# Second-layer feed-forward: operand-twist pacing, a plain second pair, and interleaved final normalisation and output

A Trainium2 kernel in Tile, reviewed for correctness before it was run.

## The reference

~~~python
import math
import jax, jax.numpy as jnp
from jax import lax
import numpy as np
D_MODEL = 1024
BATCH = 1
SEQ = 1024
DEPTH = 2
N_MIXERS = 2
N_META = 16
POOL_WINDOWS = (2, 4, 8, 16)
N_POOL_GROUPS = len(POOL_WINDOWS)
POOL_GC = D_MODEL // N_POOL_GROUPS
HEAD_DIM = 64
N_HEADS = D_MODEL // (2 * HEAD_DIM)
V_DIM = 2 * HEAD_DIM
Q_BLOCK = 128
N_BUCKETS = 32
MAX_DISTANCE = 128
D_FF = ((8 * D_MODEL + 3 * 256 - 1) // (3 * 256)) * 256
N_POOL_LAYERS = (DEPTH + 1) // 2
N_ATTN_LAYERS = DEPTH // 2
RMS_EPS = 1e-6
NEG_INF = -1e30
kernel_name = "hybrid_pool_diffattn_swiglu"
def rms_norm(x, g):
    xf = x.astype(jnp.float32)
    y = xf * lax.rsqrt(jnp.mean(xf * xf, axis=-1, keepdims=True) + RMS_EPS)
    return (y * g.astype(jnp.float32)).astype(x.dtype)
def pool_mixer(h, w_groups, scale):
    B, L, D = h.shape
    hf = h.astype(jnp.float32)
    c0 = jnp.concatenate([jnp.zeros((B, 1, D), jnp.float32), jnp.cumsum(hf, axis=1)], axis=1)
    t = jnp.arange(L)
    outs = []
    for g, w in enumerate(POOL_WINDOWS):
        sl = slice(g * POOL_GC, (g + 1) * POOL_GC)
        cg = c0[:, :, sl]
        lead = jnp.concatenate([jnp.zeros((B, w - 1, POOL_GC), jnp.float32), cg[:, : L + 1 - w]], axis=1)
        cnt = jnp.minimum(t + 1, w).astype(jnp.float32)[None, :, None]
        pooled = (cg[:, 1:] - lead) / cnt - hf[:, :, sl]
        outs.append(pooled.astype(h.dtype) @ w_groups[g])
    return jnp.concatenate(outs, axis=-1) * scale
def t5_causal_bucket(rel):
    n = jnp.maximum(rel, 0)
    max_exact = N_BUCKETS // 2
    nf = jnp.maximum(n, max_exact).astype(jnp.float32)
    large = max_exact + (jnp.log(nf / max_exact) / math.log(MAX_DISTANCE / max_exact)
                         * (N_BUCKETS - max_exact)).astype(jnp.int32)
    large = jnp.minimum(large, N_BUCKETS - 1)
    return jnp.where(n < max_exact, n, large)
def diff_attention(h, w_qkv, w_o, lq1, lk1, lq2, lk2, subln_g, rel_bias, lambda_init):
    B, L, D = h.shape
    Lp = ((L + Q_BLOCK - 1) // Q_BLOCK) * Q_BLOCK
    pad = ((0, 0), (0, Lp - L), (0, 0))
    qkv = h @ w_qkv
    q, k, v = jnp.split(qkv, 3, axis=-1)
    q = jnp.pad(q, pad).reshape(B, Lp, N_HEADS, 2, HEAD_DIM).transpose(0, 2, 3, 1, 4)
    k = jnp.pad(k, pad).reshape(B, Lp, N_HEADS, 2, HEAD_DIM).transpose(0, 2, 3, 1, 4)
    v = jnp.pad(v, pad).reshape(B, Lp, N_HEADS, V_DIM).transpose(0, 2, 1, 3).astype(jnp.float32)
    lam = (jnp.exp(jnp.sum(lq1.astype(jnp.float32) * lk1.astype(jnp.float32)))
           - jnp.exp(jnp.sum(lq2.astype(jnp.float32) * lk2.astype(jnp.float32))) + lambda_init)
    scale = 1.0 / math.sqrt(HEAD_DIM)
    kpos = jnp.arange(Lp)
    def block(i):
        q0 = i * Q_BLOCK
        qb = lax.dynamic_slice_in_dim(q, q0, Q_BLOCK, axis=3)
        rel = (q0 + jnp.arange(Q_BLOCK))[:, None] - kpos[None, :]
        bias = rel_bias[t5_causal_bucket(rel)].astype(jnp.float32).transpose(2, 0, 1)
        s = jnp.einsum('bhmqd,bhmkd->bhmqk', qb, k).astype(jnp.float32) * scale + bias[None, :, None]
        s = jnp.where(rel >= 0, s, NEG_INF)
        p = jax.nn.softmax(s, axis=-1)
        a = p[:, :, 0] - lam * p[:, :, 1]
        return jnp.einsum('bhqk,bhkv->bhqv', a, v)
    o = lax.map(block, jnp.arange(Lp // Q_BLOCK))
    o = o.transpose(1, 0, 3, 2, 4).reshape(B, Lp, N_HEADS, V_DIM)[:, :L]
    o = rms_norm(o, subln_g) * (1.0 - lambda_init)
    return o.reshape(B, L, D).astype(h.dtype) @ w_o
def swiglu(h, w_gate, w_up, w_down):
    return (jax.nn.silu(h @ w_gate) * (h @ w_up)) @ w_down
def setup_inputs(seed: int = 0) -> dict:
    key = jax.random.key(seed)
    ks = jax.random.split(key, 20)
    f32 = jnp.float32
    nrm = lambda k, s, sc: jax.random.normal(k, s, f32) * sc
    D, F = D_MODEL, D_FF
    return {
        "x": nrm(ks[0], (BATCH, SEQ, D), 1.0),
        "meta_tokens": nrm(ks[1], (N_META, D), 1.0),
        "rel_bias": nrm(ks[2], (N_BUCKETS, N_HEADS), 0.5),
        "mix_norm_g": 1.0 + nrm(ks[3], (DEPTH, D), 0.05),
        "ffn_norm_g": 1.0 + nrm(ks[4], (DEPTH, D), 0.05),
        "pool_w": nrm(ks[5], (N_POOL_LAYERS, N_POOL_GROUPS, POOL_GC, POOL_GC), POOL_GC ** -0.5),
        "pool_scale": 1.0 + nrm(ks[6], (N_POOL_LAYERS, D), 0.1),
        "attn_w_qkv": nrm(ks[7], (N_ATTN_LAYERS, D, 3 * D), D ** -0.5),
        "attn_w_o": nrm(ks[8], (N_ATTN_LAYERS, D, D), D ** -0.5),
        "lambda_q1": nrm(ks[9], (N_ATTN_LAYERS, HEAD_DIM), 0.1),
        "lambda_k1": nrm(ks[10], (N_ATTN_LAYERS, HEAD_DIM), 0.1),
        "lambda_q2": nrm(ks[11], (N_ATTN_LAYERS, HEAD_DIM), 0.1),
        "lambda_k2": nrm(ks[12], (N_ATTN_LAYERS, HEAD_DIM), 0.1),
        "subln_g": 1.0 + nrm(ks[13], (N_ATTN_LAYERS, V_DIM), 0.05),
        "ffn_w_gate": nrm(ks[14], (DEPTH, D, F), D ** -0.5),
        "ffn_w_up": nrm(ks[15], (DEPTH, D, F), D ** -0.5),
        "ffn_w_down": nrm(ks[16], (DEPTH, F, D), F ** -0.5),
        "final_norm_g": 1.0 + nrm(ks[17], (D,), 0.05),
    }
def reference(x, meta_tokens, rel_bias, mix_norm_g, ffn_norm_g, pool_w, pool_scale,
              attn_w_qkv, attn_w_o, lambda_q1, lambda_k1, lambda_q2, lambda_k2, subln_g,
              ffn_w_gate, ffn_w_up, ffn_w_down, final_norm_g):
    B = x.shape[0]
    meta = jnp.broadcast_to(meta_tokens.astype(x.dtype)[None], (B, N_META, D_MODEL))
    h = jnp.concatenate([meta, x], axis=1)
    for i in range(DEPTH):
        hn = rms_norm(h, mix_norm_g[i])
        j = i // N_MIXERS
        if i % N_MIXERS == 0:
            h = h + pool_mixer(hn, pool_w[j], pool_scale[j])
        else:
            lambda_init = 0.8 - 0.6 * math.exp(-0.3 * i)
            h = h + diff_attention(hn, attn_w_qkv[j], attn_w_o[j], lambda_q1[j], lambda_k1[j],
                                   lambda_q2[j], lambda_k2[j], subln_g[j], rel_bias, lambda_init)
        h = h + swiglu(rms_norm(h, ffn_norm_g[i]), ffn_w_gate[i], ffn_w_up[i], ffn_w_down[i])
    h = rms_norm(h, final_norm_g)
    return h[:, N_META:]
_drawn_inputs = setup_inputs
def setup_inputs(seed=0):
    import zlib
    import numpy as np
    out = dict(_drawn_inputs(seed))
    spreads = {}
    factors = {}
    for name, (base, spread) in spreads.items():
        noise = np.random.default_rng([zlib.crc32(name.encode()), seed]).standard_normal(out[name].shape)
        drawn = base * np.exp(spread * noise) if base else spread * noise
        out[name] = __import__('jax').numpy.asarray(drawn.astype(out[name].dtype))
    for name, factor in factors.items():
        out[name] = (out[name] * factor).astype(out[name].dtype)
    return out
~~~

## The kernel before

This version passed the check below.

Parts that the change does not touch are left out, as marked.

~~~python
import math
from contextlib import ExitStack, nullcontext
import numpy as np
import concourse.bass as bass
import concourse.tile as tile
from concourse import mybir
F32 = mybir.dt.float32
F32R = mybir.dt.float32r
AF = mybir.ActivationFunctionType
ALU = mybir.AluOpType
AX = mybir.AxisListType
P = 128
D = 1024
KT = D // P
N_META = 16
SEQ = 1024
L = SEQ + N_META
F = 2816
FT = F // P
NH = 8
HD = 64
WC = (348, 348, 344)
C0 = (0, 348, 696)
NCH = 3
WMAX = 348
XW = 384
HALO = 16
BANDW = P + HALO
ZPAD = 164
NWARM = 12
HOLD = 5
START = "s0 s2 m0 s4 t1 m1 h1 g00 q0 s6 l1 t0 q1 g01 m2 h0 m3 o p1 a0 q2 q3 a1 a2 l0 p0 t2 n g10 g11 x h2 r l2 p2"
FINLAG = (0, 14, 7)
LASTPOOL = 3
PAIRS = {1: 0, 3: 2, 5: 4, 7: 6}
OUTS = ({0: 0, 2: 1, 4: 3, 6: 5, 7: 7}, PAIRS, PAIRS)
JOB = 6
NPRE = 3
EARLY = 4
HALF = 512
OFF1 = {1: 0, 2: 512, 0: 768}
W1 = {1: 512, 2: 256, 0: 256}
NT = 6
NRING = 5
PLAN = [1, 0, 1, 2, 1, 0, 2, 13]
PLANB = [4, 3, 2, 6, 0, 3, 2, 1]
# ... lines 47 to 50 left out
KB = 116
NKB = 9
NBUCK = 32
MAXDIST = 128
EPS = 1e-6
NEG = -1e30
LAMBDA_INIT = 0.8 - 0.6 * math.exp(-0.3 * 1)
BW = 240
NU = BW + P - 1
VCOLS = {"mix0": 0, "ffn0": 8, "mix1": 16, "ffn1": 24, "fin": 32, "pscale": 40, "subg": 48}
PACE = {1: (1, 0.75, 1, 1, 0.7), 2: (4, 1, 1, 1.5, 0.7)}
ORD = {getattr(mybir.EngineType, n) for n in ("PE","Activation","DVE","Pool",)}
def kblocks(n):
    return [(b, min(KB, L - b * KB)) for b in range(-(-n // KB))]
def drain(*gens):
    gens = list(gens)
    while gens:
        for g in list(gens):
            if next(g, gens) is gens:
                gens.remove(g)
def fill(gen, n):
    for _ in range(n):
        next(gen, None)
def weave(main, side):
    debt = 0.0
    for lead in side:
        debt += lead or 0.0
        while debt >= 1.0:
            next(main, None)
            debt -= 1.0
def seq(*gens):
    for g in gens:
        yield from g
class Trunk:
    def __init__(self, ctx, tc, ap):
        self.ctx, self.tc, self.nc, self.ap = ctx, tc, tc.nc, ap
        nc = self.nc
        self.const = ctx.enter_context(tc.tile_pool(name="const", bufs=1))
        self.xnp = ctx.enter_context(tc.tile_pool(name="xnp", bufs=6))
        self.wk = ctx.enter_context(ExitStack())
        self.wp = self.wk.enter_context(tc.tile_pool(name="wp", bufs=4))
        self.keep = self.wk.enter_context(tc.tile_pool(name="keep", bufs=1))
        self.tw = WMAX
        self.nd = 0
        self.psA = ctx.enter_context(tc.tile_pool(name="psA", bufs=2, space=bass.MemoryType.PSUM))
        self.psB = ctx.enter_context(tc.tile_pool(name="psB", bufs=4, space=bass.MemoryType.PSUM))
        c = self.const
        self.ident = c.tile([P, P], F32, name="ident")
        self.ones = c.tile([P, P], F32, name="ones")
        self.vec = c.tile([P, 49], F32, name="vec")
        self.eps = c.tile([P, 1], F32, name="eps")
        self.flip = c.tile([P, P], F32, name="flip")
# ... lines 103 to 105 left out
        self.pre = {0: {"w": {}}}
    def gcol(self, nm, k):
        o = VCOLS[nm] + k
        return self.vec[:, o : o + 1]
    def psb(self, nm):
        return self.psB.tile([P, 512], F32, tag="b", name=nm)
    def psa(self, nm):
        return self.psA.tile([P, 2, 512], F32, tag="a", name=nm)
    def slot(self, i, dt, nm):
        return self.keep.tile([P, 3 * WMAX], dt, tag=f"d{i}", name=nm)
    def small(self, dt, nm):
        return self.keep.tile([P, WMAX], dt, tag="ah", bufs=7, name=nm)
    def fetch_w(self, src, pool, nm, tag, raw=None):
        if raw is None:
            raw = self.wp.tile([P, D], F32, tag="raw", bufs=2, name=f"raw_{nm}")
        self.nc.sync.dma_start(raw, src)
        return raw, pool, nm, tag
    def split_w(self, raw, pool, nm, tag, eng=None, pieces=1):
        nc = self.nc
        eng = eng or nc.vector
        if pool is self.keep:
            wh, wl = (self.slot(2 * self.nd + i, F32R, f"{nm}_{s}")[:, :D] for i, s in enumerate("hl"))
            self.nd = (self.nd + 1) % 4
        else:
            wh = pool.tile([P, D], F32R, tag=f"{tag}h", name=f"{nm}_h")
            wl = pool.tile([P, D], F32R, tag=f"{tag}l", name=f"{nm}_l")
        nc.scalar.copy(wh, raw)
        step = D // pieces
        for o in range(0, D, step):
            sl = slice(o, o + step)
            eng.tensor_tensor(wl[:, sl], raw[:, sl], wh[:, sl].bitcast(F32), op=ALU.subtract)
        return wh, wl
    def load_w(self, src, pool, nm, tag, eng=None, pieces=1):
        return self.split_w(*self.fetch_w(src, pool, nm, tag), eng, pieces)
    def mm3(self, out, w, x, first, last, skip=False):
        nc = self.nc
        wh, wl = w
        xh, xl = x
        nc.tensor.matmul(out, wh, xh, start=first, stop=False, skip_group_check=skip)
        nc.tensor.matmul(out, wh, xl, start=False, stop=False, skip_group_check=skip)
        nc.tensor.matmul(out, wl, xh, start=False, stop=last, skip_group_check=skip)
    def rstd_gen(self, out, h, a, b, nm, lag=9, wide=False, ys=None):
        nc = self.nc
        w = b - a
        acc = self.tp.tile([P, self.tw], F32, tag="acc", bufs=3, name=f"acc_{nm}")
        terms = [acc]
        if ys:
            nc.scalar.activation(self.warm, next(ys)[:, 0:1].bitcast(F32), AF.Sqrt, bias=self.eps, scale=0.0)
        late = []
        for k in range(KT):
            if ys:
                next(ys)
                if late:
                    late.pop()()
            sq = self.tp.tile([P, self.tw], F32, tag="sq", bufs=4, name=f"sq_{nm}_{k}")
            nc.scalar.activation(sq[:, :w], h[:, k, a:b], AF.Square)
            if ys and k == LASTPOOL + 1:
                acc = self.tp.tile([P, self.tw], F32, tag="acc", bufs=3, name=f"acc2_{nm}")
                terms.append(acc)
                n = 0
            elif ys and k == KT - 1:
                terms.append(sq)
            elif k:
                eng = nc.vector if (ys and k > LASTPOOL) or (w > WMAX and k % 2) else nc.gpsimd
                def add(eng=eng, acc=acc, x=(acc if n else prev), sq=sq):
                    eng.tensor_tensor(acc[:, :w], x[:, :w], sq[:, :w], op=ALU.add)
                if ys and eng is nc.vector:
                    late.append(add)
                else:
# ... lines 175 to 178 left out
            prev = sq
        for _ in range(lag):
            yield
        yield from self.rstd_tail(out, terms, w, nm, wide)
    def stat_mm(self, ps, t, w, i):
        blk = [(j, min(KB, w - j)) for j in range(0, w, KB)]
        for j, (o, n) in enumerate(blk):
            c = i * len(blk) + j
            self.nc.tensor.matmul(ps[:n, c : c + 1], t[:, o : o + n], self.ones[:, 0:1], start=True, stop=True)
    def rstd_tail(self, out, terms, w, nm, wide=False, ps=None):
        nc = self.nc
        acc = terms[0]
        if wide:
            pair = self.psa(f"msr_{nm}")
        given = ps is not None
        if not given:
            ps = pair[:, 0, :] if wide else self.psb(f"ms_{nm}")
        blk = [(j, min(KB, w - j)) for j in range(0, w, KB)]
        ncol, nt = len(blk), len(terms)
        rows = min(n for _, n in blk)
        st = self.tp.tile([P, 3, 5], F32, tag="st", bufs=2, name=f"st_{nm}")
        for i, t in enumerate(terms):
            if not given:
                self.stat_mm(ps, t, w, i)
        parts = [(0, ncol, KB)] if rows == KB else [(0, ncol - 1, KB), (ncol - 1, ncol, rows)]
        for c0, c1, n in parts:
            src = ps[:n, c0:c1]
            if nt > 1:
                src = st[:n, 2, c0:c1]
                nc.vector.tensor_reduce(src, ps[:n, : nt * ncol].rearrange("p (i j) -> p j i", j=ncol)[:, c0:c1, :], op=ALU.add, axis=AX.X)
            nc.scalar.activation(st[:n, 0, c0:c1], src, AF.Sqrt, bias=self.eps[:n], scale=1.0 / D)
            nc.vector.reciprocal(st[:n, 1, c0:c1], st[:n, 0, c0:c1])
        yield
        pr = pair[:, 1, :] if wide else self.psb(f"mr_{nm}")
        for j, (o, n) in enumerate(blk):
            nc.tensor.matmul(pr[:, o : o + n], st[:n, 1, j : j + 1].to_broadcast([n, P]), self.ident[:n, :n], start=True, stop=True)
        nc.scalar.copy(acc[:, :w], pr[:, :w])
        out[nm] = acc
    def rstd(self, h, a, b, nm, lag=0):
        out = {}
        drain(self.rstd_gen(out, h, a, b, nm, lag))
        return out[nm]
    def norm_gen(self, out, h, c, a, b, g, nm, lag=9, npool=3, acc=None, wide=False, ps=None):
# ... lines 222 to 227 left out
        xh = self.xnp.tile([P, KT, XW], F32R, tag="xx", name=f"xh_{nm}")
        xl = self.xnp.tile([P, KT, XW], F32R, tag="xx", name=f"xl_{nm}")
        for k in range(KT):
            t = self.tp.tile([P, WMAX], F32, tag="xt", bufs=3, name=f"xt_{nm}_{k}")
# ... lines 232 to 236 left out
        out[c] = (xh, xl)
    def norm_split(self, h, c, a, b, g, nm, lag=9, npool=3):
        out = {}
        drain(self.norm_gen(out, h, c, a, b, g, nm, lag, npool))
        return out[c]
    def new_h(self, nm, cs=range(NCH)):
        pools = (self.keep, self.keep, self.hp2)
        return [pools[c].tile([P, KT, WMAX], F32, tag=f"h{c}", name=f"h{c}_{nm}") for c in cs]
    def open_ffn_pools(self, ctx):
        tc = self.tc
        self.fp = ctx.enter_context(tc.tile_pool(name="fp", bufs=7, reuse_waits="tile"))
        self.tp = ctx.enter_context(tc.tile_pool(name="tp", bufs=2, reuse_waits="tile"))
        self.hp2 = ctx.enter_context(tc.tile_pool(name="hp2", bufs=1, reuse_waits="tile"))
    def band_setup(self, mx, raw):
        nc = self.nc
        zero = self.tp.tile([P, WMAX], F32, tag="xt", bufs=3, name="zero")[:, :ZPAD]
        self.bt = mx.tile([P, ZPAD + 4 * (BANDW + ZPAD)], F32R, name="bt")
        self.bdl = mx.tile([P, 4, HALO], F32R, name="bdl")
# ... lines 255 to 263 left out
        for g in range(4):
            d = raw[g // 2][:, 2 * BANDW + (g % 2) * HALO : 2 * BANDW + (g % 2) * HALO + HALO]
            nm = f"bt0_{g}"
            t = self.fp.tile([P, WMAX], F32R, tag="al", name=nm) if g % 2 else self.small(F32R, nm)
# ... lines 268 to 271 left out
    def tok_tile(self, c):
        n = WC[c] + (HALO if c else 0)
        return self.xnp.tile([P, 3, D], F32, tag="xx", name=f"tr_{c}"), [min(P, n - P * j) for j in range(3)]
# ... lines 275 to 283 left out
    def tok_tools(self, c, raw, rows):
        nc = self.nc
        xh = self.xnp.tile([P, 3, D], F32R, tag="xx", name=f"th_{c}")
        xl = self.xnp.tile([P, 3, D], F32R, tag="xx", name=f"tl_{c}")
        st = [self.tp.tile([P, 3], F32, tag="tst", bufs=6, name=f"tst_{c}_{j}") for j in range(3)]
        def stat(j):
# ... lines 290 to 292 left out
            nc.vector.reciprocal(st[j][:r, 2:3], st[j][:r, 1:2])
        def hi(j, eng):
            r = rows[j]
            rs = st[j][:r, 2:3]
# ... lines 297 to 321 left out
    def pool_split(self, c, ps, ks, pp):
        nc = self.nc
        w = WC[c]
        for k in ks:
            ph = self.small(F32R, f"ph_{c}_{k}")
            nc.scalar.activation(ph[:, :w], ps[k][:, :w], AF.Copy, scale=self.gcol("mix0", k))
            pl = self.fp.tile([P, WMAX], F32R, tag="al", name=f"pl_{c}_{k}")
# ... lines 329 to 341 left out
    def start(self, mx, tok, raw_band, pw, pre, nxt, load_rest):
# ... lines 343 to 378 left out
        acc = self.tp.tile([P, WMAX], F32, tag="acc", bufs=3, name="acc_f00")
        terms = [acc]
        pp, sqs = {}, {}
        def split(*ks):
            self.pool_split(0, ps, ks, pp)
        def mixed(g):
            for m in (2 * g, 2 * g + 1):
                self.pool_out(0, m, [pp[2 * g], pp[2 * g + 1]], pw)
        def square(g):
            for m in (2 * g, 2 * g + 1):
                sq = sqs[m] = self.tp.tile([P, WMAX], F32, tag="sq", bufs=4, name=f"sq_f00_{m}")
# ... lines 390 to 411 left out
        V, S, G = nc.vector, nc.scalar, nc.gpsimd
# ... lines 413 to 432 left out
    def mix_gen(self, c, tok, pw, terms, lead, rate, given):
# ... lines 434 to 449 left out
        def square(g):
            for m in (2 * g, 2 * g + 1):
                sq = self.tp.tile([P, WMAX], F32, tag="sq", bufs=4, name=f"sq_f0{c}_{m}")
# ... lines 453 to 470 left out
    def ffn(self, l, xn, rng, done, head=None, hook=None, tailhook=None, nf=2, pre=None, begin=None, cs=range(NCH)):
# ... lines 472 to 474 left out
        def phase_a(f, c, g, u, by_k=False):
# ... lines 476 to 485 left out
            st = self.tp.tile([P, WMAX], F32, tag="silu", bufs=3, name=f"s_{l}_{f}_{c}")
# ... lines 487 to 490 left out
            al = self.fp.tile([P, WMAX], F32R, tag="al", name=f"al_{l}_{f}_{c}")
# ... lines 492 to 494 left out
        def phase_b(j, fs, c, ms=range(KT)):
# ... lines 496 to 498 left out
            for m in ms:
# ... lines 500 to 504 left out
                yield
        def load_gu(f, eng=None):
            return (
                self.load_w(ap["gate"][l * FT + f], self.wp, f"g{l}_{f}", "w", eng),
                self.load_w(ap["up"][l * FT + f], self.wp, f"u{l}_{f}", "w", eng),
            )
        def load_d(f, eng=None):
            down[f] = self.load_w(ap["down"][l * FT + f], self.keep, f"d{l}_{f}", "d", eng)
        for j, fs in enumerate(chunks):
# ... lines 514 to 559 left out
    def ring0(self, nm):
        self.nring = getattr(self, "nring", -1) + 1
        tag = ("wl", "raw", "wl")[self.nring % 3]
        if tag == "raw":
            return self.wp.tile([P, D], F32R, tag="raw", bufs=2, name=nm)
        return self.wp.tile([P, D], F32R, tag=tag, name=nm)
# ... lines 566 to 570 left out
    def raw0(self, src, nm):
        t = self.wp.tile([P, D], F32, tag="wh", name=nm)
        self.nc.sync.dma_start(t, src)
        return t
    def t0(self, nm):
# ... lines 576 to 578 left out
        return self.tp.tile([P, WMAX], F32, tag=tag, bufs=4 if tag == "sq" else 3, name=nm)
    def twist0(self, xn):
        V = self.nc.vector
# ... lines 582 to 584 left out
        T = self.T0 = {(n, hl, k): row((n - 1) * 8 + hl * 4 + k) for n in (1, 2, 3) for hl in range(2) for k in range(4)}
        for k in range(4):
            for hl in range(2):
                T[4, hl, k] = xn[1][hl][:, k, :WMAX]
        def part(j, i, k):
            return [xn[j][hl][:, 4 * i + k, :WMAX].bitcast(F32) for hl in range(2)]
        def pair(n, k):
            return [T[n, hl, k] for hl in range(2)]
        def diff(nm, a, b, op=ALU.subtract):
            d, e = self.t0(f"{nm}d"), self.t0(f"{nm}e")
            V.tensor_tensor(d, a[0], b[0], op=op)
            V.tensor_tensor(e, a[1], b[1], op=op)
            V.tensor_tensor(d, d, e, op=ALU.add)
            return d
        def more(nm, a, b, op):
            d = self.t0(f"{nm}d")
            V.tensor_tensor(d, a[0], b, op=op)
# ... lines 602 to 624 left out
    def wino0(self, p, nm, src, xn, use):
        nc, ap = self.nc, self.ap
        V, G = nc.vector, nc.gpsimd
# ... lines 628 to 636 left out
        A = {(i + 1, k + 1): raw[i][:, k * HALF : k * HALF + HALF] for i in range(2) for k in range(2)}
        w2 = WC[2]
        xw = self.psa(f"xw_{nm}0_{p}")
        X, W = (xw[:, i, :WMAX] for i in range(2))
# ... lines 641 to 660 left out
        Y = bank("y0")[:, :WMAX]
# ... lines 662 to 678 left out
        Z = bank("z0")[:, :WMAX]
# ... lines 680 to 695 left out
    def up0(self, p, xn, s, acts):
        nc = self.nc
        def use(i, j, t):
# ... lines 699 to 701 left out
            al = self.fp.tile([P, WMAX], F32R, tag="al", name=f"al0_{p}_{i}_{j}")[:, : WC[j]]
# ... lines 703 to 721 left out
    def setup_bias(self):
# ... lines 723 to 725 left out
        self.lam = c.tile([P, 1], F32, name="lam")
        self.subg = c.tile([P, 1], F32, name="subg")
        with tc.tile_pool(name="su", bufs=1) as su:
            rb = su.tile([NBUCK + 1, NH], F32, name="rb")
            oh = su.tile([NBUCK + 1, NU + 1], F32, name="oh")
# ... lines 731 to 735 left out
            vs = su.tile([NH, NU + 1], F32, name="vs")
            nc.vector.tensor_copy(vs, ps[:NH, : NU + 1])
            nc.sync.dma_start(self.vdram, vs)
            lv = su.tile([P, 4, HD], F32, name="lv")
            for i in range(4):
                nc.sync.dma_start(lv[:, i, :], ap["lam"][i : i + 1, :].to_broadcast([P, HD]))
            pr = su.tile([P, 2, HD], F32, name="pr")
            nc.vector.tensor_tensor(pr[:, 0, :], lv[:, 0, :], lv[:, 1, :], op=ALU.mult)
            nc.vector.tensor_tensor(pr[:, 1, :], lv[:, 2, :], lv[:, 3, :], op=ALU.mult)
            sm = su.tile([P, 2], F32, name="sm")
            nc.vector.tensor_reduce(sm, pr, op=ALU.add, axis=AX.X)
            ex = su.tile([P, 2], F32, name="ex")
            nc.scalar.activation(ex, sm, AF.Exp)
            nc.vector.scalar_tensor_tensor(self.lam, ex[:, 0:1], LAMBDA_INIT, ex[:, 1:2], op0=ALU.add, op1=ALU.subtract)
            nc.vector.tensor_scalar(self.subg, self.gcol("subg", 0), 1.0 - LAMBDA_INIT, None, op0=ALU.mult)
    def load_bias(self, h, s):
        raw = self.small(F32, f"braw_{h}")[:, :BW]
# ... lines 753 to 759 left out
    def attn_prep(self, h):
        s = self.pre.pop(h, {"w": {}})
        pl = self.ap_pool
        def new(i, n):
            nm = f"qk{i}_{h}"
            t = pl.tile([P, L], F32R, tag=f"qk{i}", name=nm) if h % 2 else self.slot(i, F32R, nm)
# ... lines 766 to 771 left out
        v = self.keep.tile([P, KT, WMAX], F32R, tag=f"h{c}", name=f"vhl_{h}").rearrange("p k n -> p (k n)")
        s["vhl"] = v[:KB, : NKB * 2 * P].rearrange("p (b n) -> p b n", n=2 * P)
        return s
    def proj_w(self, h, s, wi):
        if wi not in s["w"]:
            s["w"][wi] = self.load_w(self.ap["wqkv"][wi * NH + h], self.wp, f"w{wi}_{h}", "w", self.nc.gpsimd if h else None, 4)
    def proj_step(self, h, s, xn, step):
        nc, ap = self.nc, self.ap
        wi, c = divmod(step, NCH)
        wt = s["w"][wi]
        if c == 1 and wi < 2:
            self.proj_w(h, s, wi + 1)
        a = N_META if (wi == 0 and c == 0) else 0
        b = WC[c]
        xh, xl = xn[c]
        ps = self.psb(f"pj_{h}_{wi}_{c}")
        for k in range(KT):
            ww = [t[:, k * P : k * P + P] for t in wt]
# ... lines 790 to 793 left out
        half = [slice(HD * m, HD * m + HD) for m in range(2)]
        if wi == 0:
            o -= N_META
            sc = HD ** -0.5
            for m in range(2):
                own, oth = half[m], half[1 - m]
                q = s["qs", m]
                nc.scalar.activation(q[own, o : o + w], ps[own, :w], AF.Copy, scale=sc)
                nc.vector.scalar_tensor_tensor(q[oth, o : o + w], ps[own, :w], sc, q[own, o : o + w].bitcast(F32), op0=ALU.mult, op1=ALU.subtract)
        elif wi == 1:
            for m in range(2):
                own, oth = half[m], half[1 - m]
# ... lines 806 to 840 left out
    def scores(self, h, s, i):
# ... lines 842 to 875 left out
        st6 = self.sp.tile([P, 6], F32, tag="st6", name=f"st6_{h}_{i}")
        negm, ssum, rs = (st6[:, 2 * z : 2 * z + 2] for z in range(3))
        E = [None, None]
# ... lines 879 to 882 left out
        for m in (1, 0):
# ... lines 884 to 888 left out
            if k0:
                nm2 = self.sp.tile([P, 2], F32, tag="nm2", bufs=2, name=f"nm2_{h}_{m}")
# ... lines 891 to 897 left out
            if k0:
                s2 = self.sp.tile([P, 1], F32, tag="s2", bufs=2, name=f"s2_{h}_{m}")
# ... lines 900 to 912 left out
    def flip_a(self, h, i, a):
# ... lines 914 to 916 left out
        ah = self.ap_pool.tile([KB, NKB, P], F32R, tag="ath", bufs=1, name=f"ath_{h}_{i}")
        al = self.ap_pool.tile([KB, NKB, P], F32R, tag="atl", bufs=1, name=f"atl_{h}_{i}")
# ... lines 919 to 929 left out
    def attend(self, h, s, i, aa, o8, ssq):
# ... lines 931 to 943 left out
        part = self.sp.tile([P, 2 * P], F32, tag="part", bufs=1, name=f"part_{h}_{i}")
# ... lines 945 to 947 left out
    def finish_head(self, h, o8, ssq):
        nc = self.nc
        st = self.sp.tile([P, 8], F32, tag="ost", bufs=2, name=f"ost_{h}")
        nc.scalar.activation(st, ssq, AF.Sqrt, bias=self.eps, scale=1.0 / (2 * HD))
        r8 = self.sp.tile([P, 8], F32, tag="r8", bufs=2, name=f"r8_{h}")
# ... lines 953 to 955 left out
    def store_head(self, h, o8, ox, rng):
        nc = self.nc
        for j in range(2):
# ... lines 959 to 962 left out
            if ox is None:
                pair = [self.ap_pool.tile([P, 512], F32R, tag="oo", bufs=2, name=f"oo{i}_{h}_{j}") for i in range(2)]
# ... lines 965 to 974 left out
    def new8(self, nm):
        a = [self.xnp.tile([P, 3, D], F32R, tag="xx", name=f"{nm}_{hl}").rearrange("p a b -> p (a b)") for hl in range(2)]
        return a, []
    def rest8(self, t, nm):
        t[1].append(self.xnp.tile([P, 3, D], F32R, tag="xx", name=f"{nm}_2").rearrange("p a b -> p (a b)"))
# ... lines 980 to 1012 left out
    def attention(self, xn, rng):
        tc = self.tc
        self.odram = tc.dram_tile((NH, 2, P, SEQ), F32, name="odram")
        with tc.tile_pool(name="att", bufs=1, reuse_waits="tile") as apool, tc.tile_pool(name="att_s", bufs=4, reuse_waits="tile") as sp:
            self.ap_pool, self.sp = apool, sp
            self.qz = [[apool.tile([P, P], F32R, tag=f"qz{j}{m}", name=f"qz{j}{m}") for m in range(2)] for j in range(2)]
# ... lines 1019 to 1032 left out
            for h in range(NH):
# ... lines 1034 to 1051 left out
                o8 = apool.tile([P, 8, P], F32, tag="o8", bufs=2, name=f"o8_{h}")
                ssq = sp.tile([P, 8], F32, tag="ssq", bufs=2, name=f"ssq_{h}")
# ... lines 1054 to 1097 left out
        return ox, ws, part
    def wo_part(self, ms, ox, ws, part):
        for n, m in enumerate(ms):
            if n % 2 == 0:
                pair = self.psa(f"wop_{m}")
            ps = part[m] = pair[:, n % 2, :]
            for k in range(NH - 1):
                ww = [t[:, k * P : k * P + P] for t in ws[m]]
                self.mm3(ps, ww, [self.part8(ox, hl, k) for hl in range(2)], k == 0, False)
    def wo_gen(self, ms, ox, ws, part):
        nc = self.nc
        h = self.hh[1]
# ... lines 1110 to 1131 left out
    def tt(self, nm, dt=F32):
        return self.tmp.tile([P, HALF], dt, tag="t", name=nm)
    def norm_half(self, j, g, nm, out):
# ... lines 1135 to 1147 left out
        st = self.tmp.tile([P, 2, 4], F32, tag="st", bufs=2, name=f"st_{nm}")
# ... lines 1149 to 1163 left out
        for k in range(KT):
            t = self.tt(f"xt_{nm}_{k}")
            nc.vector.scalar_tensor_tensor(t, h[:, k, :], self.gcol(g, k), r, op0=ALU.mult, op1=ALU.mult)
            xh, xl = (self.part8(x, hl, k) for hl in range(2))
            nc.scalar.copy(xh, t)
            eng = nc.gpsimd if k % 2 else nc.vector
            eng.tensor_tensor(xl, t, xh.bitcast(F32), op=ALU.subtract)
            yield
    def split(self, src, hi, lo, eng=None):
        self.nc.scalar.copy(hi, src)
        (eng or self.nc.vector).tensor_tensor(lo, src, hi.bitcast(F32), op=ALU.subtract)
    def unit(self, src, nm, pool=None, tag="u", eng=None, f2=False):
        t = (pool or self.ring).tile([P, 2, HALF], F32R, tag=tag, name=nm)
        hi, lo = t[:, 0, :], t[:, 1, :]
        if f2:
            self.split(src, *(v.rearrange("p (f n) -> p f n", f=2) for v in (hi, lo)), eng)
        else:
            self.split(src, hi, lo, eng)
        return hi, lo
    def raw2(self, srcs, nm):
        t = self.rawp.tile([P, 2, D], F32, tag="raw", name=nm)
        for i, src in enumerate(srcs):
            self.nc.sync.dma_start(t[:, i, :], src)
        return t
    def twist_gen(self, x):
        nc = self.nc
        V, G = nc.vector, nc.gpsimd
        def part(j, i, hl, k):
            return self.part8(x[j], hl, 4 * i + k).bitcast(F32)
        def diff(nm, a, b, op=ALU.subtract):
            d, e = self.tt(f"{nm}d"), self.tt(f"{nm}e")
            V.tensor_tensor(d, a[0], b[0], op=op)
            G.tensor_tensor(e, a[1], b[1], op=op)
            V.tensor_tensor(d, d, e, op=ALU.add)
            return d
        def less(nm, a, b):
            d = self.tt(f"{nm}d")
            V.tensor_tensor(d, a[0], b, op=ALU.subtract)
            V.tensor_tensor(d, d, a[1], op=ALU.add)
            return d
        tq = {(n, hl): self.tq.tile([P, 4, HALF], F32R, tag=f"T{n}{hl}", name=f"T{n}{hl}") for n, hl in ((3, 1), (2, 0), (2, 1), (1, 0), (1, 1))}
        self.T = {}
        for k in range(4):
# ... lines 1207 to 1210 left out
            self.T[3, 0, k] = x[k // 2][1][0][:, o : o + HALF]
        def pair(n, k):
            return [self.T[n, hl, k] for hl in range(2)]
        for k in range(4):
            b11, b12, b21, b22 = ([part(j, i, hl, k) for hl in range(2)] for i in range(2) for j in range(2))
            t3 = diff(f"t3_{k}", b22, b12)
            self.split(t3, *pair(3, k), G)
            t1 = diff(f"t1_{k}", b12, b11)
            self.split(t1, *pair(1, k), G)
            t2 = less(f"t2_{k}", b22, t1)
            self.split(t2, *pair(2, k), G)
            yield
        yield True
        for k in range(4):
            t4 = diff(f"t4_{k}", [part(0, 1, hl, k) for hl in range(2)], [t.bitcast(F32) for t in pair(2, k)])
            self.split(t4, *pair(4, k), G if k % 2 else V)
            yield
        yield True
        for k in range(4):
            b12 = diff(f"b12_{k}", [part(0, 0, hl, k) for hl in range(2)], [t.bitcast(F32) for t in pair(1, k)], ALU.add)
            self.split(b12, *pair(4, k), G)
    def acts1(self, ps, f, lo, w, s, ah, al):
        nc = self.nc
        st = self.tt(f"s1_{f}_{lo}")
        nc.scalar.activation(st[:, :w], ps[:, 0, :w], AF.Silu)
        nc.vector.tensor_tensor(st[:, :w], ps[:, 1, :w], st[:, :w], op=ALU.mult)
        self.split(st[:, :w], ah[:, s, lo : lo + w], al[:, s, lo : lo + w])
    def plain_up(self, f, x, lo, w, gu, s, a):
        j, o = divmod(lo, HALF)
        ps = self.psa(f"gu1_{f}_{lo}")
        for i in range(2 * KT):
            g, k = i % 2, i // 2
            ww = [t[:, (k % 4) * P : (k % 4) * P + P] for t in gu[g][k // 4]]
            self.mm3(ps[:, g, :w], ww, [self.part8(x[j], hl, k)[:, o : o + w] for hl in range(2)], k == 0, k == KT - 1)
            if i % 2:
                yield
        self.acts1(ps, f, lo, w, s, *a)
    def gu_units(self, f, nm, late=None):
        ap = self.ap
        raw = self.raw2([ap["gate"][FT + f], ap["up"][FT + f]], f"raw_{nm}")
        return [[self.unit(raw[:, g, i * HALF : i * HALF + HALF], f"{nm}_{g}{i}", *((late, f"e{g}{i}") if late and g + i else ())) for i in range(2)] for g in range(2)]
    def wino(self, p, nm, src, x, use):
        nc, ap = self.nc, self.ap
        V, G = nc.vector, nc.gpsimd
        held = {}
        def hold(i, j, b):
            if nm == "u" and i == j == 1:
                t = self.actp.tile([P, HALF], F32, tag="ex", name=f"c{nm}_{p}_{i}{j}")
# ... lines 1259 to 1267 left out
        A = {(i + 1, k + 1): raw[:, i, k * HALF : k * HALF + HALF] for i in range(2) for k in range(2)}
        S = dict(enumerate(self.z, 1))
        def sub(o, a, b, op=ALU.subtract):
            G.tensor_tensor(S[o], a, b, op=op)
        xw = self.psa(f"xw_{nm}_{p}")
        X, W = xw[:, 0, :], xw[:, 1, :]
# ... lines 1274 to 1286 left out
        Y = self.psb(f"y2_{nm}_{p}")
# ... lines 1288 to 1302 left out
        Z = self.psb(f"y3_{nm}_{p}")
# ... lines 1304 to 1310 left out
    def new_a(self, p):
        return [self.actp.tile([P, 2, 2 * HALF], F32R, tag=f"a{i}", name=f"a{i}_{p}") for i in "hl"]
# ... lines 1313 to 1330 left out
    def down_add(self, m, lo, w, ps):
        h = self.H[:, m, lo : lo + w]
        self.nc.vector.tensor_tensor(h, h, ps, op=ALU.add)
    def down_gen(self, p, a):
        raw = self.down_raw(p)
        for q in range(4):
            u = self.down_unit(p, raw, q)
            for e in range(2):
# ... lines 1339 to 1343 left out
                yield
    def down_chunk(self, p, us, a, lo, w):
        for m in range(KT):
            ps = self.psb(f"yd_{p}_{m}_{lo}")[:, :w]
            self.down_mm(ps, us[m // 2], m % 2, a, lo, w, (0, 1), True, True)
            self.down_add(m, lo, w, ps)
            yield
    def down_last(self, p, us, a, lo, w):
        ps = [self.psa(f"yd_{p}_0_{lo}")[:, 0, :w]] + [self.psb(f"yd_{p}_{m}_{lo}")[:, :w] for m in range(1, 5)]
        for m in range(5):
            self.down_mm(ps[m], us[m // 2], m % 2, a, lo, w, (0,), True, False)
        yield a[0][:, 1, lo:]
        for m in range(KT):
            if m > 4:
                ps.append(self.psb(f"yd_{p}_{m}_{lo}")[:, :w])
                self.down_mm(ps[m], us[m // 2], m % 2, a, lo, w, (0,), True, False)
            self.down_mm(ps[m], us[m // 2], m % 2, a, lo, w, (1,), False, True)
            self.down_add(m, lo, w, ps[m])
            yield
    def final(self, c, ys=None):
        nc, ap = self.nc, self.ap
        w, o = W1[c], OFF1[c]
        h = self.H[:, :, o : o + w]
        ro = {}
        for n, _ in enumerate(self.rstd_gen(ro, h, 0, w, f"fin{c}", FINLAG[c], c == 1, ys)):
            if ys:
                for k in (1, 4, 6):
                    nc.scalar.activation(h[:, k, :], h[:, k, :], AF.Copy, scale=self.gcol("fin", k))
            yield
        r = ro[f"fin{c}"]
        yield
        pk = (1, 4, 6) if ys else (1, 4)
        for k in range(KT):
            hk = h[:, k, :]
            if k in pk:
                if not ys:
                    nc.scalar.activation(hk, hk, AF.Copy, scale=self.gcol("fin", k))
                nc.gpsimd.tensor_tensor(hk, hk, r[:, :w], op=ALU.mult)
            else:
                nc.vector.scalar_tensor_tensor(hk, hk, self.gcol("fin", k), r[:, :w], op0=ALU.mult, op1=ALU.mult)
            yield
            if k in OUTS[c]:
                k0 = OUTS[c][k]
                nc.sync.dma_start(ap["out"].rearrange("(k p) n -> p k n", p=P)[:, k0 : k + 1, o : o + w], h[:, k0 : k + 1, :])
    def layer1(self, ox, ws, part):
        nc, tc, ap = self.nc, self.tc, self.ap
        NP = FT // 2
        with ExitStack() as right, ExitStack() as left:
            with tc.using_default_side("right"):
                hp = right.enter_context(tc.tile_pool(name="hp", bufs=1, reuse_waits="tile"))
                self.tmp = right.enter_context(tc.tile_pool(name="tmp", bufs=NT, reuse_waits="tile"))
            self.H = H = hp.tile([P, KT, 2 * HALF], F32, name="H")
# ... lines 1396 to 1400 left out
            for i in range(2):
                t = self.keep.tile([P, KT, WMAX], F32R, tag=f"h{i}", name=f"wor_{i}").rearrange("p k n -> p (k n)")
                raw = self.wp.tile([P, D], F32, tag="raw", bufs=2, name=f"raw_wor_{i}")
                nc.sync.dma_start(raw, ap["wo2"][i])
                self.split(raw, t[:, :D], t[:, D : 2 * D])
                wr.append((t[:, :D], t[:, D : 2 * D]))
            for m in range(4):
                ws[m] = self.load_w(ap["wo"][m], self.keep, f"wo_{m}", "d")
            drain(self.wo_last(ox[0], wr))
            n0 = self.norm_half(0, "ffn1", "f10", x)
            drain(self.wo_gen(list(range(4, KT)) + list(range(4)), ox[1], ws, part), n0)
            self.wk.close()
            self.rawp = left.enter_context(tc.tile_pool(name="rawp", bufs=2, reuse_waits="tile"))
            self.ring = left.enter_context(tc.tile_pool(name="ring", bufs=NRING, reuse_waits="tile"))
            self.actp = left.enter_context(tc.tile_pool(name="actp", bufs=1, reuse_waits="tile"))
            self.z = [self.actp.tile([P, HALF], F32, tag=f"z{i}", name=f"z{i}") for i in range(4)]
            a = self.new_a(0)
            n1 = self.norm_half(1, "ffn1", "f11", x)
            gu = {}
            def plain(j, s):
                if s not in gu:
                    gu[s] = self.gu_units(s, f"c{s}{j}")
                yield from self.plain_up(s, x, j * HALF, HALF, gu[s], s, a)
            drain(seq(plain(0, 0), plain(0, 1)), n1)
            del gu[0]
            tqx = ExitStack()
            self.tq = tqx.enter_context(tc.tile_pool(name="tq", bufs=1, reuse_waits="tile"))
            tw = self.twist_gen(x)
            drain(plain(1, 1))
            next(tw)
            drain(plain(1, 0))
            next(tw)
            dg = self.down_gen(0, a)
            while not next(tw):
                fill(dg, 2)
            while not next(tw):
                fill(dg, 1)
            drain(dg)
            for p in range(1, NP - 1):
                s = {}
                drain(self.gate_gen(p, x, s))
                if p > 1:
                    drain(self.down_gen(p - 1, a))
                a = self.new_a(p)
                drain(self.up_gen(p, x, s, a))
            p = NP - 1
            drain(tw)
            tqx.close()
            late = left.enter_context(tc.tile_pool(name="late", bufs=1, reuse_waits="tile"))
            self.tp = left.enter_context(tc.tile_pool(name="tpl", bufs=2, reuse_waits="tile"))
            self.tw = HALF
            prev, a = a, self.new_a(p)
            gu = [self.gu_units(2 * p, "e0"), None]
            aa = lambda s, c: self.plain_up(2 * p + s, x, OFF1[c], W1[c], gu[s], s, a)
            down = self.down_gen(p - 1, prev)
            drain(aa(0, 1))
            drain(down)
            drain(aa(0, 2))
            drain(aa(0, 0))
            gu[1] = self.gu_units(2 * p + 1, "e1", late)
            raw = self.down_raw(p)
            us = [self.down_unit(p, raw, q, late, f"d{q}") for q in range(4)]
            drain(aa(1, 1))
            drain(self.down_chunk(p, us, a, OFF1[1], W1[1]))
            drain(seq(aa(1, 2), self.down_chunk(p, us, a, OFF1[2], W1[2])), self.final(1))
            drain(aa(1, 0), self.final(2))
            with tc.manual_schedule(engines=ORD):
                drain(self.final(0, self.down_last(p, us, a, OFF1[0], W1[0])))
    def run(self):
        nc, tc, ap = self.nc, self.tc, self.ap
        full = [(0, w) for w in WC]
        tail = [(N_META, WC[0]), (0, WC[1]), (0, WC[2])]
        self.hdram = hdram = tc.dram_tile((P, KT, L), F32, name="hdram")
        with ExitStack() as fctx:
# ... lines 1475 to 1480 left out
            warm = self.warm = self.const.tile([P, 1], F32, name="warm")
            nc.scalar.activation(warm, self.eps, AF.Sqrt)
            mctx = ExitStack()
            mx = mctx.enter_context(tc.tile_pool(name="mx", bufs=1, reuse_waits="tile"))
# ... lines 1485 to 1488 left out
            for j in range(2):
                t = self.tp.tile([P, WMAX], F32, tag="silu", bufs=3, name=f"raw_band{j}")
# ... lines 1491 to 1494 left out
            pw = [self.fetch_w(ap["pw"][j], self.keep, f"pw{j}", "d") for j in range(2)]
            pre = {"gu": {}, "d": {}}
            def fetch_gu(f, sides=(0, 1)):
                if f not in pre["gu"]:
                    pre["gu"][f] = [], self.new_h("w", (2 - f,))[0].rearrange("p k n -> p (k n)")
                jobs, stage = pre["gu"][f]
# ... lines 1501 to 1525 left out
            def head(c):
                w = WC[c]
                acc = self.tp.tile([P, WMAX], F32, tag="acc", bufs=3, name=f"acc_f0{c}")
# ... lines 1529 to 1591 left out
def kernel(**inputs):
# ... lines 1593 to 1625 left out
    for name, a in arrs.items():
        arrays[f"in_{name}_dram"] = a
        ap[name] = nc.dram_tensor(f"in_{name}_dram", a.shape, mybir.dt.from_np(a.dtype), kind="ExternalInput").ap()
    ap["out"] = nc.dram_tensor("out_0_dram", (D, SEQ), F32, kind="ExternalOutput").ap()
# ... lines 1630 to 1634 left out
~~~

## The change

The second feed-forward block now computes pair 1 with plain matmuls. The preparation of the Winograd operands is spread in small steps between those matmuls, with most of its elementwise work on the Vector engine instead of GpSimd. The final RMS norm is split into a statistics part and an output part, so that the outputs of the first two column chunks can fill Vector time during the last up-projection and the last down-projection. For head 0, the low half of the V weights is now formed on GpSimd.

~~~diff
--- before.py
+++ after.py
@@ -143,9 +143,9 @@
         xh, xl = x
         nc.tensor.matmul(out, wh, xh, start=first, stop=False, skip_group_check=skip)
         nc.tensor.matmul(out, wh, xl, start=False, stop=False, skip_group_check=skip)
         nc.tensor.matmul(out, wl, xh, start=False, stop=last, skip_group_check=skip)
-    def rstd_gen(self, out, h, a, b, nm, lag=9, wide=False, ys=None):
+    def rstd_gen(self, out, h, a, b, nm, lag=9, wide=False, ys=None, extra=None):
         nc = self.nc
         w = b - a
         acc = self.tp.tile([P, self.tw], F32, tag="acc", bufs=3, name=f"acc_{nm}")
         terms = [acc]
@@ -154,8 +154,9 @@
         late = []
         for k in range(KT):
             if ys:
                 next(ys)
+                next(extra)
                 if late:
                     late.pop()()
             sq = self.tp.tile([P, self.tw], F32, tag="sq", bufs=4, name=f"sq_{nm}_{k}")
             nc.scalar.activation(sq[:, :w], h[:, k, a:b], AF.Square)
@@ -178,8 +179,10 @@
                 n = 0
             prev = sq
         for _ in range(lag):
             yield
+        if ys:
+            drain(extra)
         yield from self.rstd_tail(out, terms, w, nm, wide)
     def stat_mm(self, ps, t, w, i):
         blk = [(j, min(KB, w - j)) for j in range(0, w, KB)]
         for j, (o, n) in enumerate(blk):
@@ -773,9 +776,9 @@
         s["vhl"] = v[:KB, : NKB * 2 * P].rearrange("p (b n) -> p b n", n=2 * P)
         return s
     def proj_w(self, h, s, wi):
         if wi not in s["w"]:
-            s["w"][wi] = self.load_w(self.ap["wqkv"][wi * NH + h], self.wp, f"w{wi}_{h}", "w", self.nc.gpsimd if h else None, 4)
+            s["w"][wi] = self.load_w(self.ap["wqkv"][wi * NH + h], self.wp, f"w{wi}_{h}", "w", self.nc.gpsimd if h or wi == 2 else None, 4)
     def proj_step(self, h, s, xn, step):
         nc, ap = self.nc, self.ap
         wi, c = divmod(step, NCH)
         wt = s["w"][wi]
@@ -1189,17 +1192,17 @@
         nc = self.nc
         V, G = nc.vector, nc.gpsimd
         def part(j, i, hl, k):
             return self.part8(x[j], hl, 4 * i + k).bitcast(F32)
-        def diff(nm, a, b, op=ALU.subtract):
+        def diff(nm, a, b, op=ALU.subtract, eng=V):
             d, e = self.tt(f"{nm}d"), self.tt(f"{nm}e")
             V.tensor_tensor(d, a[0], b[0], op=op)
-            G.tensor_tensor(e, a[1], b[1], op=op)
+            eng.tensor_tensor(e, a[1], b[1], op=op)
             V.tensor_tensor(d, d, e, op=ALU.add)
             return d
-        def less(nm, a, b):
+        def more(nm, a, b):
             d = self.tt(f"{nm}d")
-            V.tensor_tensor(d, a[0], b, op=ALU.subtract)
+            V.tensor_tensor(d, a[0], b, op=ALU.add)
             V.tensor_tensor(d, d, a[1], op=ALU.add)
             return d
         tq = {(n, hl): self.tq.tile([P, 4, HALF], F32R, tag=f"T{n}{hl}", name=f"T{n}{hl}") for n, hl in ((3, 1), (2, 0), (2, 1), (1, 0), (1, 1))}
         self.T = {}
@@ -1213,22 +1216,24 @@
             return [self.T[n, hl, k] for hl in range(2)]
         for k in range(4):
             b11, b12, b21, b22 = ([part(j, i, hl, k) for hl in range(2)] for i in range(2) for j in range(2))
             t3 = diff(f"t3_{k}", b22, b12)
-            self.split(t3, *pair(3, k), G)
+            self.split(t3, *pair(3, k))
+            yield
+            t2 = more(f"t2_{k}", b11, t3)
+            self.split(t2, *pair(2, k))
+            yield
             t1 = diff(f"t1_{k}", b12, b11)
-            self.split(t1, *pair(1, k), G)
-            t2 = less(f"t2_{k}", b22, t1)
-            self.split(t2, *pair(2, k), G)
+            self.split(t1, *pair(1, k))
             yield
         yield True
         for k in range(4):
             t4 = diff(f"t4_{k}", [part(0, 1, hl, k) for hl in range(2)], [t.bitcast(F32) for t in pair(2, k)])
-            self.split(t4, *pair(4, k), G if k % 2 else V)
+            self.split(t4, *pair(4, k))
             yield
         yield True
         for k in range(4):
-            b12 = diff(f"b12_{k}", [part(0, 0, hl, k) for hl in range(2)], [t.bitcast(F32) for t in pair(1, k)], ALU.add)
+            b12 = diff(f"b12_{k}", [part(0, 0, hl, k) for hl in range(2)], [t.bitcast(F32) for t in pair(1, k)], ALU.add, G)
             self.split(b12, *pair(4, k), G)
     def acts1(self, ps, f, lo, w, s, ah, al):
         nc = self.nc
         st = self.tt(f"s1_{f}_{lo}")
@@ -1359,33 +1364,32 @@
                 self.down_mm(ps[m], us[m // 2], m % 2, a, lo, w, (0,), True, False)
             self.down_mm(ps[m], us[m // 2], m % 2, a, lo, w, (1,), False, True)
             self.down_add(m, lo, w, ps[m])
             yield
-    def final(self, c, ys=None):
+    def final_rstd(self, c, ro, ys=None, extra=None):
+        nc = self.nc
+        w, o = W1[c], OFF1[c]
+        h = self.H[:, :, o : o + w]
+        for _ in self.rstd_gen(ro, h, 0, w, f"fin{c}", FINLAG[c], c == 1, ys, extra):
+            if ys:
+                for k in (1, 4, 6):
+                    nc.scalar.activation(h[:, k, :], h[:, k, :], AF.Copy, scale=self.gcol("fin", k))
+            yield
+    def final_out(self, c, ro, pk=()):
         nc, ap = self.nc, self.ap
         w, o = W1[c], OFF1[c]
         h = self.H[:, :, o : o + w]
-        ro = {}
-        for n, _ in enumerate(self.rstd_gen(ro, h, 0, w, f"fin{c}", FINLAG[c], c == 1, ys)):
-            if ys:
-                for k in (1, 4, 6):
-                    nc.scalar.activation(h[:, k, :], h[:, k, :], AF.Copy, scale=self.gcol("fin", k))
-            yield
         r = ro[f"fin{c}"]
-        yield
-        pk = (1, 4, 6) if ys else (1, 4)
         for k in range(KT):
             hk = h[:, k, :]
             if k in pk:
-                if not ys:
-                    nc.scalar.activation(hk, hk, AF.Copy, scale=self.gcol("fin", k))
                 nc.gpsimd.tensor_tensor(hk, hk, r[:, :w], op=ALU.mult)
             else:
                 nc.vector.scalar_tensor_tensor(hk, hk, self.gcol("fin", k), r[:, :w], op0=ALU.mult, op1=ALU.mult)
-            yield
             if k in OUTS[c]:
                 k0 = OUTS[c][k]
                 nc.sync.dma_start(ap["out"].rearrange("(k p) n -> p k n", p=P)[:, k0 : k + 1, o : o + w], h[:, k0 : k + 1, :])
+            yield
     def layer1(self, ox, ws, part):
         nc, tc, ap = self.nc, self.tc, self.ap
         NP = FT // 2
         with ExitStack() as right, ExitStack() as left:
@@ -1416,32 +1420,35 @@
             self.z = [self.actp.tile([P, HALF], F32, tag=f"z{i}", name=f"z{i}") for i in range(4)]
             a = self.new_a(0)
             n1 = self.norm_half(1, "ffn1", "f11", x)
             gu = {}
-            def plain(j, s):
-                if s not in gu:
-                    gu[s] = self.gu_units(s, f"c{s}{j}")
-                yield from self.plain_up(s, x, j * HALF, HALF, gu[s], s, a)
+            def plain(j, f):
+                if f not in gu:
+                    gu[f] = self.gu_units(f, f"c{f}{j}")
+                yield from self.plain_up(f, x, j * HALF, HALF, gu[f], f % 2, a)
+            def paced(gen, side, step):
+                for n, _ in enumerate(gen):
+                    if n % step == step - 1 and side:
+                        if next(side[0], True):
+                            side.clear()
             drain(seq(plain(0, 0), plain(0, 1)), n1)
             del gu[0]
             tqx = ExitStack()
             self.tq = tqx.enter_context(tc.tile_pool(name="tq", bufs=1, reuse_waits="tile"))
             tw = self.twist_gen(x)
-            drain(plain(1, 1))
-            next(tw)
-            drain(plain(1, 0))
-            next(tw)
-            dg = self.down_gen(0, a)
-            while not next(tw):
-                fill(dg, 2)
-            while not next(tw):
-                fill(dg, 1)
-            drain(dg)
-            for p in range(1, NP - 1):
+            paced(seq(plain(1, 1), plain(1, 0)), [tw], 4)
+            paced(self.down_gen(0, a), [tw], 2)
+            a = self.new_a(1)
+            one = [tw]
+            paced(seq(plain(1, 2), plain(1, 3)), one, 4)
+            while one and not next(tw):
+                pass
+            del gu[2]
+            paced(seq(plain(0, 3), plain(0, 2)), [tw], 3)
+            for p in range(2, NP - 1):
                 s = {}
                 drain(self.gate_gen(p, x, s))
-                if p > 1:
-                    drain(self.down_gen(p - 1, a))
+                drain(self.down_gen(p - 1, a))
                 a = self.new_a(p)
                 drain(self.up_gen(p, x, s, a))
             p = NP - 1
             drain(tw)
@@ -1461,12 +1468,21 @@
             raw = self.down_raw(p)
             us = [self.down_unit(p, raw, q, late, f"d{q}") for q in range(4)]
             drain(aa(1, 1))
             drain(self.down_chunk(p, us, a, OFF1[1], W1[1]))
-            drain(seq(aa(1, 2), self.down_chunk(p, us, a, OFF1[2], W1[2])), self.final(1))
-            drain(aa(1, 0), self.final(2))
+            ro = {}
+            drain(seq(aa(1, 2), self.down_chunk(p, us, a, OFF1[2], W1[2])), self.final_rstd(1, ro))
+            o1 = self.final_out(1, ro)
+            tail = self.final_rstd(2, ro)
+            for n, _ in enumerate(aa(1, 0)):
+                next(tail, None)
+                if n % 2:
+                    next(o1)
+            drain(tail)
+            extra = seq(self.final_out(2, ro), o1)
             with tc.manual_schedule(engines=ORD):
-                drain(self.final(0, self.down_last(p, us, a, OFF1[0], W1[0])))
+                drain(self.final_rstd(0, ro, self.down_last(p, us, a, OFF1[0], W1[0]), extra))
+                drain(self.final_out(0, ro, (1, 4, 6)))
     def run(self):
         nc, tc, ap = self.nc, self.tc, self.ap
         full = [(0, w) for w in WC]
         tail = [(N_META, WC[0]), (0, WC[1]), (0, WC[2])]
~~~

## The check

The check is the build for the chip, then a run in the instruction-level simulator with its race detector on. The run must end, and the outputs must be finite and agree with the reference within bounds. The ways it can end:

A. it passes
B. a data race: two accesses to the same memory (SBUF, PSUM or DRAM) that nothing orders, a PSUM bank conflict among them
C. a semaphore race: a wait that different increments can meet, or an increment or clear that is not ordered with a wait and can change what the wait sees
D. deadlock or hang: instructions wait on each other for ever, whether the build finds the cycle, the simulator stops, or the run times out
E. NaN or inf turns up in an output or on the way
F. wrong values: finite, but they differ from the reference by more than the check allows
G. a read of memory that was never written or still holds another tile's data, or an access out of bounds
H. the build refuses the kernel: no space, an operand or instruction that the hardware rules do not allow, or a check of the builder such as low-precision accumulation
I. the chip stops the program with an error

## The review, before the run

**Least trusted: the `acc` tiles in the tail.** `rstd_gen` takes `acc` from `self.tp` with `tag="acc", bufs=3`. `rstd_tail` returns that same tile (`acc = terms[0]`, `out[nm] = acc`), so each `r = ro[f"fin{c}"]` holds a slot until the last read in `final_out`. With `ys`, `rstd_gen` takes a second tile, `acc2_fin0`, at `k == LASTPOOL + 1`. That makes four tiles on three slots: `acc_fin1`, `acc_fin2`, `acc_fin0`, `acc2_fin0`. Previously chunks 1 and 2 were drained before `final(0, ...)`, so two slots were free.

Counts in the new order:
- `aa(1, 0)` yields 8 times, and `if n % 2: next(o1)` advances `o1` four times. The ops for k=4..7 of `final_out(1)`, which read `acc_fin1`, remain.
- `extra = seq(self.final_out(2, ro), o1)` holds 8 + 4 yields. The k loop takes 8 of them and `drain(extra)` takes the rest. No `StopIteration` escapes.
- `acc_fin0` is first written by GpSimd at k=1 and takes the third slot.
- The k=5 add is the first write of `acc2_fin0`. It goes to `late` and is popped at k=6, after the seventh `next(extra)`.
- At that point `acc_fin2` still has one reader, the k=7 op of `final_out(2)` from the eighth `next(extra)`. `acc_fin1` has four readers left, all in `drain(extra)`. `acc_fin0` is needed until the end.

No slot is free. All blocking readers are Vector `scalar_tensor_tensor` ops, since `pk=()`, and all are written after the `acc2_fin0` add, which is also on Vector. The region is under `tc.manual_schedule(engines=ORD)`, and `ORD` includes DVE. If that keeps written order, the add waits for a slot that only a later instruction of its own engine can release. Ordinary scheduling could move the readers forward; a fixed order cannot. With `o1` first in `extra`, `acc_fin1` would be finished by k=3.

**Other tail items.**
- `down_last` gives 1 + 8 yields, matching the warm-up `next(ys)` plus eight.
- `FINLAG[0]` is 0, so `rstd_gen` yields once for chunk 0 and the `fin` gain on k=1,4,6 is applied once. `final_out(0, ro, (1, 4, 6))` then multiplies only by `r` there. Chunks 1 and 2 use `pk=()` and apply gain and `r` together.
- Column ranges 0–511, 512–767 and 768–1023 of `H` are disjoint. Each output DMA follows the writes of its pair.
- PSUM in the tail is unchanged: the output ops take none, and the `down_last` and statistics order is as before.
- `sq` (4 slots) is enough for sq4..sq7.

**Twist algebra.** T3 = B22−B12, T1 = B12−B11, and T2 = B11+T3 equals the old B22−T1. `more` adds both halves of B11. `t3` lives across a yield, but `tmp` has six slots and few are live; this part is freely scheduled.

**Pacing.** Stage 1 has 12 yields, then `True`. The plain matmuls give 16 yields at step 4, so four advances. `down_gen` appears to give 8, so four more, and the next 16 plain yields give four. The `while one and not next(tw)` line then consumes the `True`, and it also handles an early clear. Stage 2 needs five advances; n=2,5,8,11,14 supplies them.

**Aliases.** Part of `T[4]`'s setup is left out. Stage 3 restores B12 into `pair(4, k)`, so T4 evidently overwrites B12. Both `plain(1, 2)` and `plain(1, 3)` are written before stage 2; during stage 2 only `x[0]` feeds matmuls.

**Ring and activations.** The order 2, 3 | 3, 2 repeats the working 0, 1 | 1, 0 pattern on `NRING = 5`. `new_a(1)` comes after every read of the old `a`. The closure reads the rebound `a`, and `f % 2` selects the right row. The first trip of the loop, p=2, drains `gate_gen` and then `down_gen(1, a)`.

**`proj_w`.** GpSimd reads and writes SBUF only, as it already does for later heads.

Semaphores come from Tile, so a race is unlikely. No uninitialised read was found.

Chances: A 9%, B 1%, C 1%, D 83%, E 1%, F 2%, G 1%, H 2%, I 0%.

Forecast: D

## The result

The version deadlocked.

~~~text
DeadlockException: Deadlock detected!
Tile acc2_fin0_19868 (needed by I-19890, InstTensorTensor from kernel.py::172) is waiting for a slot of tag 'acc' of pool 'tpl' (bufs=3); all of that tag's slots are held by acc_fin0_19806, acc_fin1_19554, acc_fin2_19713.
If the tiles on a line above must be live at the same time, raise bufs= for their tag or give some of them another tag.
  line 1646, in kernel: with tile.TileContext(nc, schedule_with_timeline_sim=True) as tc, ExitStack() as ctx:
~~~

## The repair

A later version passed the same check. Against the failing version:

~~~diff
--- before.py
+++ after.py
@@ -1472,19 +1472,19 @@
             ro = {}
             drain(seq(aa(1, 2), self.down_chunk(p, us, a, OFF1[2], W1[2])), self.final_rstd(1, ro))
             o1 = self.final_out(1, ro)
             tail = self.final_rstd(2, ro)
             for n, _ in enumerate(aa(1, 0)):
                 next(tail, None)
                 if n % 2:
                     next(o1)
             drain(tail)
-            extra = seq(self.final_out(2, ro), o1)
+            extra = seq(o1, self.final_out(2, ro))
             with tc.manual_schedule(engines=ORD):
                 drain(self.final_rstd(0, ro, self.down_last(p, us, a, OFF1[0], W1[0]), extra))
                 drain(self.final_out(0, ro, (1, 4, 6)))
     def run(self):
         nc, tc, ap = self.nc, self.tc, self.ap
         full = [(0, w) for w in WC]
         tail = [(N_META, WC[0]), (0, WC[1]), (0, WC[2])]
         self.hdram = hdram = tc.dram_tile((P, KT, L), F32, name="hdram")
         with ExitStack() as fctx:
~~~

## Why

The tool stops on a first write. `acc2_fin0`, needed by an `InstTensorTensor` at line 172, waits for a slot of tag `acc` (bufs=3). `acc_fin1`, `acc_fin2` and `acc_fin0` hold all three. Line 172 is `eng.tensor_tensor(acc[:, :w], x[:, :w], sq[:, :w], op=ALU.add)`: line 171 before the change, moved down one by the inserted `next(extra)`.

**Why three slots are held.** `rstd_tail` hands the accumulator on as the result (`acc = terms[0]`, then `out[nm] = acc`). It therefore stays live until the last `final_out` op that reads `r = ro[f"fin{c}"]`. The version before drained `self.final(1)` and `self.final(2)` before `self.final(0, ...)`, so in code order chunks 1 and 2 had no reader left. The change moves some of those readers inside chunk 0's statistics.

**Count for the failing version:**
- `aa(1, 0)` yields 8 times. `if n % 2:` advances `o1` at n=1, 3, 5, 7, so k=0..3 of `final_out(1)` are written and k=4..7 remain.
- `extra = seq(self.final_out(2, ro), o1)` is advanced once per k of `rstd_gen(0)`.
- `acc2_fin0` is requested at k=4 (`k == LASTPOOL + 1`) but takes a slot only at its first write. That is the k=5 add, put in `late` and popped at k=6 after the seventh `next(extra)`.
- Written before that add: k=0..6 of `final_out(2)`. Written after it: k=7 of `final_out(2)` in the eighth `next(extra)`, then k=4..7 of `final_out(1)` in `drain(extra)`. `acc_fin0` is read later still, in `rstd_tail` and `final_out(0, ...)`.

In code order the waiter, the add, comes first. The readers whose end would free a slot come after it. With `pk=()` those of chunks 1 and 2 are all `nc.vector.scalar_tensor_tensor`, and the add of k=5 is on Vector too. All are written under `tc.manual_schedule(engines=ORD)`, and `ORD` names DVE. Vector must pass the add to reach the ops that release a slot, and the add cannot go without a slot.

**The repair.** Its only changed line is `extra = seq(o1, self.final_out(2, ro))`. The first four `next(extra)` calls, at k=0..3, now write k=4..7 of `final_out(1)`. The last reader of `acc_fin1` is thus three trips ahead of the add at k=6, and its slot can serve `acc2_fin0`. `acc_fin2` stays held (k=0..3 of its outputs in the loop, k=4..7 in `drain(extra)`), but three slots cover it, `acc_fin0` and `acc2_fin0`. This cures the cycle by reordering real work; no check is relaxed.

The twist changes, the pacing of the plain matmuls, the head-0 `proj_w` engine and the `final_rstd`/`final_out` split stand unchanged in the version that passed, so none needed repair.

**Not settled.** No description of `manual_schedule` is shown. That it keeps Vector in written order is inferred from its use and fits the message. Ordinary scheduling might have moved the ready readers ahead of the add (not run). The message's advice to raise `bufs`, here to 4 for `acc`, should also break the cycle if SBUF has the room, at the cost of one more tile (not run).

## On a chip

The build stops, so no program from this version reaches a chip. Had the same Vector order been emitted with the slot wait in it, Vector would have hung: the Trainium skill's "PSUM — Partial Sum Buffer" page gives VectorE a strict FIFO queue, so the later readers could never pass the waiting add. No chip run is shown.

## The review in hindsight

The review was right in letter, tile, tag and mechanism. The deciding step was to count `acc` tiles by last reader, not by the call that makes them: four tiles on three slots, with the `late` list followed to find that `acc2_fin0` is first written at k=6 "after the seventh `next(extra)`". It then listed the readers still unwritten (one of `acc_fin2`, four of `acc_fin1`) and saw that they are on the same engine as the waiter, under a fixed order.

It also wrote "With `o1` first in `extra`, `acc_fin1` would be finished by k=3", which is exactly the later repair. The one open premise of that argument, "If that keeps written order", was marked as such, and nothing printed could close it before a run. No real flaw shows in the part that decided the forecast.

## What to carry to other kernels

When a change interleaves generators that were drained one after another, recount each tag's live tiles at every first write: list the tiles whose last reader has not yet been written, and compare with `bufs`. Follow deferred writes such as the `late` list, because a tile takes its slot at the first write, not at `tile()`. Where an engine's order is fixed by hand, a reader on that engine whose end alone frees the slot must stand before the write on the same engine that needs it. Here draining `acc_fin1` first, with four reads left against eight of `acc_fin2`, freed the slot in time.
